# A change to a kernel

A Trainium2 kernel in Tile. Each change is traced through the code before it is run; then its result is given, and at the end why.

## The inputs

From the reference program:

~~~python
D_MODEL = 1024
BATCH = 1
SEQ = 1024
DEPTH = 1
DEC_BATCH = 8
DEC_SEQ = 8
PAST_LEN = 8192
PAGE_SIZE = 128
D_FF = 2816
POOL_WINDOWS = (2, 4, 8, 16)
N_POOL_GROUPS = 4
POOL_WIDTH = D_MODEL
POOL_GROUP = POOL_WIDTH // N_POOL_GROUPS
POOL_HIST = 16 - 1
SSD_EXPAND = 2
D_INNER = SSD_EXPAND * D_MODEL
SSD_HEAD_DIM = 64
N_SSD_HEADS = D_INNER // SSD_HEAD_DIM
N_SSD_GROUPS = 4
HEADS_PER_GROUP = N_SSD_HEADS // N_SSD_GROUPS
D_STATE = 128
CONV_WIDTH = 4
BC_DIM = N_SSD_GROUPS * D_STATE
CONV_DIM = D_INNER + 2 * BC_DIM
CHUNK = 128
N_BRANCHES = 2
IN_PROJ_DIM = POOL_WIDTH + D_INNER + CONV_DIM + N_SSD_HEADS + N_BRANCHES * D_MODEL
EPS = 1e-6
kernel_name = 'hybrid_pool_ssd_macaron_step'
~~~

The reference program's inputs, by name, type and shape:

~~~text
x_prompt: float32 [1, 1024, 1024]
x_sample: float32 [8, 8, 1024]
state_pool: float32 [1, 8, 15, 1024]
state_conv: float32 [1, 8, 3, 3072]
state_ssm: float32 [1, 8, 32, 64, 128]
norm_ffn1: float32 [1, 1024]
ffn1_w_in: float32 [1, 1024, 5632]
ffn1_w_out: float32 [1, 2816, 1024]
norm_mix: float32 [1, 1024]
w_in: float32 [1, 1024, 8224]
pool_w_group: float32 [1, 4, 256, 256]
pool_scale: float32 [1, 1024]
pool_w_out: float32 [1, 1024, 1024]
conv_w: float32 [1, 4, 3072]
conv_b: float32 [1, 3072]
dt_bias: float32 [1, 32]
a_log: float32 [1, 32]
d_skip: float32 [1, 32]
ssd_norm: float32 [1, 2048]
ssd_w_out: float32 [1, 2048, 1024]
w_o: float32 [1, 1024, 1024]
norm_ffn2: float32 [1, 1024]
ffn2_w_in: float32 [1, 1024, 5632]
ffn2_w_out: float32 [1, 2816, 1024]
norm_final: float32 [1024]
~~~

## The kernel

This version passes the check below. Parts that the changes do not touch are left out, as marked.

~~~python
from contextlib import ExitStack
import concourse.bass as bass
import concourse.tile as tile
from concourse import mybir
from concourse.masks import make_identity
from concourse._compat import with_exitstack
F32 = mybir.dt.float32
F32R = mybir.dt.float32r
I32 = mybir.dt.int32
AF = mybir.ActivationFunctionType
ALU = mybir.AluOpType
P = 128
D = 1024
KD = D // P
FF = 2816
NFF = FF // P
SEQ = 1024
NB, NT = 8, 8
NS = NB * NT
EPS = 1e-6
HIST = 15
CH = 128
NH, NG, HPG, HD, DS = 32, 4, 8, 64, 128
CONVD = 3072
OFF_U, OFF_Z, OFF_X, OFF_B, OFF_C = 0, 1024, 3072, 5120, 5632
OFF_DT, OFF_G0, OFF_G1 = 6144, 6176, 7200
HALVES = (0, 1)
NTOK = (512, 576)
PIECES = (((0, 512),), ((0, 288), (288, 576)), ((0, 256),), ((256, 576),))
HALF_OF = (0, 1, 1, 1)
NPAIR = (256, 288)
N_ACT, N_PAIR, N_BIG, N_PD = 42, 8, 3, 4
N_RAW, N_W = 6, 3
N_FX, N_S, N_PDF = 17, 4, 6
N_PLAIN, N_APART = (3, 2), 1
N_GATE = (6, 4)
PRODUCTS = (("1", 0), ("2", 1), ("6", 0), ("5", 2), ("7", 0), ("3", 2), ("4", 0))
N_FP = 4
STEP = (5.0, 3.8)
STEP_S = 1.0
POST, RIPE = 1.0, 3.0
GP = (1.5, 1.2)
HN_AT, HN_PACE = 25.0, 2.0
MP = 2.0
R_WAIT0 = 3.5
R_WAIT = 0.5
F_Y = 0.5
X1_AT = 4.0
T_AT, T_PACE = 2.0, 1.5
TURN_AT, CONST_AT = 60.0, 40.0
HP, HP_ST, HP_EV, HP_SC = 40, 0, 60, 80
SETS = (((0,), (1,), (2,), (3,)), ((0, 1), (2,), (3,)))
PART_AT, PART_W, PART_PACE = 20.0, 4.0, 3.0
@with_exitstack
def tile_hybrid_pool_ssd_macaron(
    ctx: ExitStack,
    tc: tile.TileContext,
    x_prompt, x_sample, state_pool, state_conv, state_ssm,
    norm_ffn1, ffn1_w_in, ffn1_w_out, norm_mix, w_in, pool_w_group, pool_scale, pool_w_out,
    conv_w, conv_b, dt_bias, a_log, d_skip, ssd_norm, ssd_w_out, w_o,
    norm_ffn2, ffn2_w_in, ffn2_w_out, norm_final,
    c_tri, c_strict, c_tri_s, c_strict_s, c_bsel, c_invcnt,
    y_prompt, y_sample, new_pool_p, new_conv_p, new_ssm_p, new_pool_s, new_conv_s, new_ssm_s,
):
    nc = tc.nc
    V, S, T, G = nc.vector, nc.scalar, nc.tensor, nc.gpsimd
    dma = nc.sync.dma_start
    cp = ctx.enter_context(tc.tile_pool(name="const", bufs=1))
    sp = ctx.enter_context(tc.tile_pool(name="work", bufs=2))
    dp = ctx.enter_context(tc.tile_pool(name="dram", bufs=1, space=bass.MemoryType.DRAM))
    uid = [0]
    def nm(s):
        uid[0] += 1
        return f"{s}_{uid[0]}"
    def act(shape=(P, 576), dt=F32, name="a"):
        return sp.tile(list(shape), dt, tag="act", bufs=N_ACT, name=nm(name))
    def pair(n, name="hl"):
        t = sp.tile([P, 2, 576], F32R, tag="pair", bufs=N_PAIR, name=nm(name))
        return t[:, 0, :n], t[:, 1, :n], t
    stage = {}
    def open_stage(name, npd):
        st = ExitStack()
        stage["p"] = st.enter_context(tc.tile_pool(name=name, bufs=2))
        stage["ps"] = st.enter_context(tc.tile_pool(name=name + "_psum", bufs=8, space=bass.MemoryType.PSUM))
        stage["npd"], stage["name"] = npd, name
        return st
    def big(dt=F32, name="b"):
        return stage["p"].tile([P, 4, 576], dt, tag="big", bufs=N_BIG, name=nm(name))
    def small(shape, name="s", bufs=2, dt=F32, pool=None):
        return (pool or stage["p"]).tile(list(shape), dt, tag=name, bufs=bufs, name=nm(name))
    def fx(dt=F32, name="x"):
        if stage["name"] == "mix":
            return act((P, 576), dt, name)
        return stage["p"].tile([P, 592], dt, tag="fx", bufs=N_FX, name=nm(name))
    def psum(tag="ps", name="ps"):
        npd = stage["npd"]
        return stage["ps"].tile([P, 512], F32, tag=tag, bufs=npd if tag == "pd" else 8 - npd, name=nm(name))
# ... lines 98 to 100 left out
        def __init__(self, gen, delay):
            self.gen, self.due, self.done = gen, pe[0] + delay, False
        def step(self):
            try:
                self.due = pe[0] + (next(self.gen) or 0.0)
            except StopIteration:
                self.done = True
                chains.remove(self)
    def start(gen, delay=0.0):
        c = Chain(gen, delay)
        chains.append(c)
        return c
    def later(delay, fn):
        def g():
            fn()
            return
            yield
        return start(g(), delay)
    def hold_back(d):
        for c in chains:
            c.due += d
    def finish(c):
        while not c.done:
            c.step()
    def tick():
        while chains:
            c = min(chains, key=lambda q: q.due)
            if c.due > pe[0]:
                return
            c.step()
    def mm(out, lhsT, rhs, start=True, stop=True, free=False):
        T.matmul(out, lhsT, rhs, start=start, stop=stop, skip_group_check=free)
        pe[0] += max(out.free_size(), 64) / 2400.0 * (1 if rhs.dtype == F32R else 4)
    def tr(out, in_, idn):
        T.transpose(out, in_, idn)
        pe[0] += 0.107
    def const(shape, src, name):
        t = cp.tile(list(shape), F32, tag=name, name=name)
        nc.scalar.dma_start(t, src)
        return t
    ident = cp.tile([P, P], F32, tag="ident", name="ident")
    make_identity(nc, ident)
    ones = cp.tile([P, P], F32, tag="ones", name="ones")
    G.memset(ones, 1.0)
    mhalf = cp.tile([P, 8], F32, tag="mhalf", name="mhalf")
    G.memset(mhalf, -0.5)
    rows = []
    def row_vec(src1d, n):
        rows.append((src1d, n))
        return sum(r[1] for r in rows[:-1])
# ... lines 151 to 161 left out
    cols = cp.tile([P, nr], F32, tag="cols", name="cols")
    def load_cols(lo_, hi_):
        rt = act((P, P), name="rows")
        at = 0
        for src, n in rows:
            if lo_ <= at < hi_:
                (dma if lo_ else nc.scalar.dma_start)(rt[at - lo_ : at - lo_ + n, :], src.rearrange("(k p) -> k p", p=P))
            at += n
        yield 8
        pt = psum("ps", "prow")
        tr(pt[:, : hi_ - lo_], rt[: hi_ - lo_, :], ident[: hi_ - lo_, : hi_ - lo_])
        V.tensor_copy(cols[:, lo_:hi_], pt[:, : hi_ - lo_])
    tri = cp.tile([P, P], F32, tag="tri", name="tri")
    strict = cp.tile([P, P], F32, tag="strict", name="strict")
    tri_s = cp.tile([NS, NS], F32, tag="tri_s", name="tri_s")
    strict_s = cp.tile([NS, NS], F32, tag="strict_s", name="strict_s")
    bsel = cp.tile([NS, NB], F32, tag="bsel", name="bsel")
    bsel3 = cp.tile([96, 4], F32, tag="bsel3", name="bsel3")
    invcnt = cp.tile([P, 16], F32, tag="invcnt", name="invcnt")
    dtb = cp.tile([NH, 1], F32, tag="dtb", name="dtb")
    Abc = cp.tile([P, NH], F32, tag="Abc", name="Abc")
    Dcol = cp.tile([P, 16], F32, tag="Dcol", name="Dcol")
    hp = [0]
    late = []
    def load_consts():
        yield from load_cols(nr0, nr1)
        yield from load_cols(nr1, nr)
        for t, src in ((tri, c_tri), (strict, c_strict), (tri_s, c_tri_s), (strict_s, c_strict_s), (bsel, c_bsel),
                       (invcnt, c_invcnt.partition_broadcast(P)), (dtb, dt_bias[0].rearrange("(h o) -> h o", o=1)),
                       (Abc, a_log[0].partition_broadcast(P))):
            hold(t, late[1][:1, 0, :1])
            dma(t, src)
        dsk = d_skip[0].rearrange("(q h) -> h q", h=2)
        for hh in range(2):
            hold(Dcol[hh * HD :], late[1][hh * HD : hh * HD + 1, 0, :1])
            dma(Dcol[hh * HD : (hh + 1) * HD, :], dsk[hh].partition_broadcast(HD))
        for i in range(3):
            hold(bsel3[i * 32 :], late[1][i * 32 : i * 32 + 1, 0, :1])
            dma(bsel3[i * 32 : (i + 1) * 32, :], c_bsel[0:32, 0:4])
        yield 12
        S.activation(Abc, Abc, AF.Exp)
        V.tensor_scalar_mul(Abc, Abc, -1.0)
    xspill = [[dp.tile([P, NTOK[h]], F32, tag=f"xs{h}_{m}", name=f"xspill{h}_{m}") for m in range(KD)] for h in HALVES]
    accd = [[dp.tile([P, NTOK[h]], F32, tag=f"ac{h}_{m}", name=f"accd{h}_{m}") for m in range(KD)] for h in HALVES]
    acs_d = [dp.tile([4, NH, CH], F32, tag=f"acsd{h}", name=f"acsd{h}") for h in HALVES]
    acs_sd = dp.tile([NH, NS], F32, tag="acssd", name="acssd")
    cd_sd = dp.tile([NH, NB], F32, tag="cdsd", name="cdsd")
    dtd_sd = dp.tile([NS, NH], F32, tag="dtdsd", name="dtdsd")
    def spill(name, n):
        return [[dp.tile([P, NTOK[h]], F32, tag=f"{name}{h}_{k}", name=f"{name}{h}_{k}") for k in range(n)] for h in HALVES]
    convd, zd, gd, dhd, dld = (spill(*a) for a in (("cv", 24), ("zd", 16), ("gd", 16), ("dh", KD), ("dl", KD)))
    xnd = [dp.tile([P, NTOK[0]], F32, tag=f"xn{k}", name=f"xnd{k}") for k in range(KD)]
    dtp = [dp.tile([P, 576], F32, tag=f"dtp{h}", name=f"dtp{h}") for h in HALVES]
    ahead = {}
    def hold(t, src):
        G.tensor_copy(t[:1, :1], src)
    def load_w(w, k0, nk, c0, ncol=P, behind=None, keep=False):
        if (k0, c0) in ahead:
            return ahead.pop((k0, c0))
        if (w.tensor.name, k0, c0) in parted:
            nth[0] += 1
            out = []
            for t, src in zip(("wh", "wl"), parted[w.tensor.name, k0, c0]):
                if nth[0] % 2:
                    o = sp.tile([P, 4 * P], F32, tag="wraw", bufs=N_RAW, name=nm(t)).bitcast(F32R)
                else:
                    o = sp.tile([P, 4 * P], F32R, tag=t, bufs=N_W, name=nm(t))
                o = o[:, : nk * P]
                dma(o.bitcast(F32), src)
                out.append(o.rearrange("p (k c) -> p k c", c=ncol))
            return tuple(out)
        raw, wh, wl = (sp.tile([P, 4 * P], d, tag=t, bufs=n, name=nm(t))[:, : nk * ncol]
                       for t, d, n in (("wraw", F32, N_RAW), ("wh", F32R, N_W), ("wl", F32R, N_W)))
        if behind is not None:
            hold(raw, behind)
        dma(raw.rearrange("p (k c) -> p k c", c=ncol),
            w[k0 * P : (k0 + nk) * P, c0 : c0 + ncol].rearrange("(k p) c -> p k c", p=P))
        with tc.high_priority(hp[0]):
            S.activation(wh, raw, AF.Copy)
            V.tensor_tensor(wl, raw, wh.bitcast(F32), op=ALU.subtract)
        if keep:
            to = [dp.tile([P, nk * P], F32, tag=nm("part"), name=nm("part")) for _ in range(2)]
            for a, b in zip(to, (wh, wl)):
                dma(a, b.bitcast(F32))
            parted[w.tensor.name, k0, c0] = to
        return wh.rearrange("p (k c) -> p k c", c=ncol), wl.rearrange("p (k c) -> p k c", c=ncol)
    parted, nth = {}, [0]
    def part(w, chunks, wait=PART_W, pace=PART_PACE):
        for k0, nk, c0 in chunks:
            t = fx(name="pr")[:, : nk * P]
            dma(t.rearrange("p (k c) -> p k c", c=P),
                w[k0 * P : (k0 + nk) * P, c0 : c0 + P].rearrange("(k p) c -> p k c", p=P))
            yield wait
            a = fx(F32R, "ph")[:, : nk * P]
            split(t, a, t.bitcast(F32R))
            to = [dp.tile([P, nk * P], F32, tag=nm("part"), name=nm("part")) for _ in range(2)]
            dma(to[0], a.bitcast(F32))
            dma(to[1], t)
            parted[w.tensor.name, k0, c0] = to
            yield pace
    def products(out, Wh, Wl, kk, cs, xs, k, nk):
        for ps_, (W, lo_) in enumerate(((Wh, False), (Wh, True), (Wl, False))):
            for (h, fh, fl), pts in zip(xs, out):
                X = (fl if lo_ else fh)[k]
                for pt, (a, b) in zip(pts, PIECES[h]):
                    mm(pt[:, : b - a], W[:, kk, cs], X[:, a:b],
                       start=(k == 0 and ps_ == 0), stop=(k == nk - 1 and ps_ == 2))
    def banks(xs, tag, name):
        return [[psum(tag, name) for _ in PIECES[x[0]]] for x in xs]
    def dense(w, rk0, nk, c0, xs, tag="pd", name="pd", keep=False):
        out = banks(xs, tag, name)
        for kb in range(0, nk, 4):
            n4 = min(4, nk - kb)
            wh, wl = load_w(w, rk0 + kb, n4, c0, keep=keep and xs[0][0] == 0)
            for kk in range(n4):
                products(out, wh, wl, kk, slice(0, P), xs, kb + kk, nk)
                tick()
        return out
    def dense2(w, rk0, c0, xs, tags=("pd", "pd"), name="pd"):
        wh, wl = load_w(w, rk0, 2, c0, 2 * P)
        for j in range(2):
            out = banks(xs, tags[j], name)
            for k in range(2):
                products(out, wh, wl, k, slice(j * P, (j + 1) * P), xs, k, 2)
            yield out
            tick()
    def split(src, hi, lo, scale=1.0):
        S.activation(hi, src, AF.Identity, scale=scale)
        if isinstance(scale, float) and scale == 1.0:
            V.tensor_tensor(lo, src, hi.bitcast(F32), op=ALU.subtract)
        else:
            V.scalar_tensor_tensor(lo, src, scale, hi.bitcast(F32), op0=ALU.mult, op1=ALU.subtract)
    def rsqrt(r, ss):
        G.tensor_tensor(r, ss, mhalf[: ss.shape[0], : ss.shape[1]], op=ALU.pow)
    def along(out, r, i, n=P):
        tr(out, r[:n, i : i + 1].broadcast_to([n, P]), ident[:n, :n])
    def rstd(tiles, h, count, out, pace=1.0):
        N = NTOK[h]
# ... lines 300 to 311 left out
        pt = psum("ps", "pss")
# ... lines 313 to 334 left out
        yield 1.5
    def scaled(out, pts, h, r):
        for pt, (a, b) in zip(pts, PIECES[h]):
            V.tensor_tensor(out[:, a:b], pt[:, : b - a], r[:, a:b], op=ALU.mult)
    def func(out, pts, h, f, scale=1.0):
        for pt, (a, b) in zip(pts, PIECES[h]):
            S.activation(out[:, a:b], pt[:, : b - a], f, scale=scale)
    def wino_weights(w, ka, kb, nk, ca, cb, raws=None):
        if raws is None:
            raws = wino_raw(w, ka, kb, nk, ca, cb)
        a11, a12, a21, a22 = raws
        def add(a, b, op, name):
            t = stage["p"].tile([P, 4 * P], F32, tag="wsum", bufs=N_S, name=nm(name))[:, : nk * P]
            with tc.high_priority(hp[0]):
                G.tensor_tensor(t, a, b, op=op)
            return t
        def parts(a):
            wh, wl = (sp.tile([P, 4 * P], F32R, tag=t, bufs=N_W, name=nm(t))[:, : nk * P] for t in ("wh", "wl"))
            with tc.high_priority(hp[0]):
                S.activation(wh, a, AF.Copy)
                V.tensor_tensor(wl, a, wh.bitcast(F32), op=ALU.subtract)
            return wh.rearrange("p (k c) -> p k c", c=P), wl.rearrange("p (k c) -> p k c", c=P)
        yield parts(a11)
        yield parts(a12)
        s1 = add(a21, a22, ALU.add, "s1")
        s2 = add(s1, a11, ALU.subtract, "s2")
        yield parts(s2)
        yield parts(s1)
        s3 = add(a11, a21, ALU.subtract, "s3")
        yield parts(s3)
        s4 = add(a12, s2, ALU.subtract, "s4")
        yield parts(s4)
        yield parts(a22)
    def wino_raw(w, ka, kb, nk, ca, cb):
        out = []
        for k0, c0 in ((ka, ca), (kb, ca), (ka, cb), (kb, cb)):
            raw = sp.tile([P, 4 * P], F32, tag="wraw", bufs=N_RAW, name=nm("wraw"))[:, : nk * P]
            dma(raw.rearrange("p (k c) -> p k c", c=P), w[k0 * P : (k0 + nk) * P, c0 : c0 + P].rearrange("(k p) c -> p k c", p=P))
            out.append(raw)
        return out
    def wino(weights, nk, xs, after, beside=True):
        banks = [[None] * 3 for _ in xs]
        for (p, b), (wh, wl) in zip(PRODUCTS, weights):
            for i, (h, X) in enumerate(xs):
                n = NPAIR[h]
                new = banks[i][b] is None
                if new:
                    banks[i][b] = psum("pd", "pw" + p)
                out = banks[i][b][:, :n]
                if h == 0 and beside:
                    both = banks[i][b].rearrange("p (a b) -> p a b", a=2)
                    for k in range(nk):
                        x = X[p][k]
                        mm(both, wh[:, k, :], x, start=new and k == 0, stop=False, free=True)
                        mm(out, wl[:, k, :], x[:, 0, :], start=False, stop=k == nk - 1, free=True)
                    after(p, i, banks[i])
                    tick()
                    continue
                for k in range(nk):
                    xh, xl = X[p][k] if h else (X[p][k][:, 0, :], X[p][k][:, 1, :])
                    for j, (W, x) in enumerate(((wh, xh), (wh, xl), (wl, xh))):
                        mm(out, W[:, k, :], x, start=new and k == 0 and j == 0, stop=k == nk - 1 and j == 2, free=True)
                after(p, i, banks[i])
                tick()
    def combine(h, xn, hi, lo, hl, X, pace):
        n = NPAIR[h]
        f, s_ = slice(0, n), slice(n, 2 * n)
# ... lines 402 to 405 left out
        def sub(out, a, b):
            G.tensor_tensor(out, a, b, op=ALU.subtract)
        def put(src, p, a=None, b=None):
            both = None
            if a is None:
                t = act((P, 576), F32R, "X")
                a, b = t[:, f], t[:, s_]
                both = t[:, : 2 * n].rearrange("p (a b) -> p a b", a=2)
            S.activation(a, src, AF.Copy)
            V.tensor_tensor(b, src, a.bitcast(F32), op=ALU.subtract)
            X[p].append((a, b) if h else both)
# ... lines 417 to 434 left out
    def ffn_in(wi, ff, xs):
        out = {}
        def after0(p, i, bk):
            A, B, C = bk
            n = NPAIR[0]
            f, s_ = slice(0, n), slice(n, 2 * n)
            if p == "1":
                out[i] = o = {"g": fx(name="g"), "t": fx(name="t"), "v": fx(name="v")}
                S.copy(o["t"][:, : 2 * n], A)
                return
            g, t, v = out[i]["g"], out[i]["t"], out[i]["v"]
            def halves(o, x):
                G.tensor_tensor(o, x[:, f], x[:, s_], op=ALU.add)
            if p == "2":
                V.tensor_tensor(g[:, : 2 * n], B, t[:, : 2 * n], op=ALU.add)
                halves(g[:, f], g)
                if len(xs) > 1:
                    S.activation(g[:, f], g[:, f], AF.Silu)
            elif p == "6":
                S.copy(v[:, : 2 * n], A)
                if len(xs) == 1:
                    tc.keep_in_program_order(S.activation(g[:, f], g[:, f], AF.Silu))
            elif p == "5":
                S.copy(t[:, : 2 * n], C)
            elif p == "7":
                V.tensor_tensor(t[:, : 2 * n], A, t[:, : 2 * n], op=ALU.add)
                halves(t[:, f], t)
            elif p == "3":
                V.tensor_tensor(v[:, : 2 * n], C, v[:, : 2 * n], op=ALU.add)
                halves(g[:, s_], v)
                S.activation(g[:, s_], g[:, s_], AF.Silu)
            else:
                S.copy(t[:, s_], A[:, s_])
                V.tensor_tensor(t[:, s_], A[:, f], t[:, s_], op=ALU.add)
                V.tensor_tensor(g[:, f], g[:, f], t[:, s_], op=ALU.mult)
                G.tensor_tensor(g[:, s_], g[:, s_], t[:, f], op=ALU.mult)
                dma(hdram[0][ff], g[:, : 2 * n])
        def after(p, i, bk):
            h = xs[i][0]
            if h == 0:
                return after0(p, i, bk)
            n = NPAIR[h]
            A, B, C = (b[:, :n] if b is not None else None for b in bk)
            if p == "1":
                t = fx(name="t")
                out[i] = o = {"g": fx(name="g"), "t1": t[:, :n], "t5": t[:, :n], "t2": t[:, n : 2 * n]}
                S.copy(o["t1"], A)
                return
            o = out[i]
            g1, g2 = o["g"][:, :n], o["g"][:, n : 2 * n]
            if p == "2":
                V.tensor_tensor(g1, B, o["t1"], op=ALU.add)
                S.activation(g1, g1, AF.Silu)
            elif p == "6":
                S.copy(o["t2"], A)
            elif p == "5":
                S.copy(o["t5"], C)
            elif p == "7":
                V.tensor_tensor(o["t5"], A, o["t5"], op=ALU.add)
            elif p == "3":
                V.tensor_tensor(g2, C, o["t2"], op=ALU.add)
                S.activation(g2, g2, AF.Silu)
            else:
                V.tensor_tensor(g1, g1, A, op=ALU.mult)
                G.tensor_tensor(g2, g2, o["t5"], op=ALU.mult)
                dma(hdram[h][ff], o["g"][:, : 2 * n])
        wino(wino_weights(wi, 0, 4, 4, ff * P, FF + ff * P), 4, xs, after)
    def ffn_in_plain(wi, ff, x):
        h = x[0]
        g = fx(name="g")
        pg, pu = banks([x], "pd", "pg")[0], banks([x], "pd", "pu")[0]
        for kb in (0, 4):
            ws = [load_w(wi, kb, 4, c0 + ff * P) for c0 in (0, FF)]
            for kk in range(4):
                for pts, (wh, wl) in zip((pg, pu), ws):
                    products([pts], wh, wl, kk, slice(0, P), [x], kb + kk, KD)
                    tick()
        func(g, pg, h, AF.Silu)
        for pt, (a, b) in zip(pu, PIECES[h]):
            V.tensor_tensor(g[:, a:b], g[:, a:b], pt[:, : b - a], op=ALU.mult)
        dma(hdram[h][ff], g[:, : NTOK[h]])
    def operands(prep, plain):
        X, behind = [{}, {}], []
        for h in HALVES:
            finish(prep[h][0])
            x = prep[h][1][0]
            gen = combine(h, x[3], x[1], x[2], x[4], X[h], T_PACE)
            def first(gen):
                for p in gen:
                    if p is None:
                        return
                    yield p
            c = start(first(gen), T_AT)
            plain(x[:3])
            behind.append(start(rest(c, gen)))
        for c in behind:
            finish(c)
        return X
    def ffn(wi, wo, prep, after, half=None, side=None):
        def plain(x):
            for ff in range(N_PLAIN[x[0]]):
                ffn_in_plain(wi, ff, x)
        X = operands(prep, plain)
        if side:
            side = start(side, PART_AT)
        for ff in range(N_PLAIN[1], N_PLAIN[0]):
            ffn_in(wi, ff, [(1, X[1])])
        for ff in range(N_PLAIN[0], NFF - N_APART):
            ffn_in(wi, ff, [(h, X[h]) for h in HALVES])
        for h in HALVES:
            for ff in range(NFF - N_APART, NFF):
                ffn_in(wi, ff, [(h, X[h])])
        if side:
            finish(side)
        for h in HALVES:
            N = NTOK[h]
            parts = [], []
            for k in range(NFF):
                own = k < 4 if h == 0 else not half and k >= NFF - 2
                if 4 <= k < 4 + N_PAIR and (h == 0 or half):
                    a, t, _ = pair(576, "hp")
                    t = t.bitcast(F32)
                else:
                    t, a = (fx(d, n_) if own else act((P, 576), d, n_) for d, n_ in ((F32, "hr"), (F32R, "hh")))
                t = t[:, :N]
                dma(t, hdram[h][k])
                split(t, a[:, :N], t.bitcast(F32R))
                parts[0].append(a)
                parts[1].append(t.bitcast(F32R))
            xt = []
            for ms in ((0, 1),) + tuple((m,) for m in range(2, KD)):
                po = [banks([(h,)], "pd", "po")[0] for _ in ms]
                for kb in range(0, NFF, 4):
                    n4 = min(4, NFF - kb)
                    for m, pts in zip(ms, po):
                        wh, wl = load_w(wo, kb, n4, m * P)
                        for kk in range(n4):
                            products([pts], wh, wl, kk, slice(0, P), [(h, *parts)], kb + kk, NFF)
                            tick()
                for m, pts in zip(ms, po):
                    x_ = fx(name="x")
                    dma(x_[:, :N], xspill[h][m])
                    for pt, (a, b) in zip(pts, PIECES[h]):
                        V.scalar_tensor_tensor(x_[:, a:b], pt[:, : b - a], 0.5, x_[:, a:b], op0=ALU.mult, op1=ALU.add)
                    xt.append(x_)
                if half and ms[-1] == KD // 2 - 1:
                    half(h, xt)
            after(h, xt)
    def rest(c, gen):
        finish(c)
        yield from gen
    hdram = [[dp.tile([P, NTOK[h]], F32, tag=f"hd{h}_{k}", name=f"hd{h}_{k}") for k in range(NFF)] for h in HALVES]
    def blocks_of(h):
        bl = [(x_prompt[0, (4 * h + i) * P : (4 * h + i + 1) * P, :], i * P, P) for i in range(4)]
        if h == 1:
            bl.append((x_sample.rearrange("b t d -> (b t) d"), 512, NS))
        return bl
    def load_x(h, out):
        N = NTOK[h]
        blocks = blocks_of(h)
        nb = len(blocks)
        ss = small((P, 4, 5), "xss", 2)
        if h == 1:
            G.memset(ss, 1.0)
        raws = []
        for src, _, c in blocks:
            raws.append([])
            for q in range(2):
                t = act((P, 512), name="xin")
                if h == 1:
                    hold(t, late[0][:1, 0, :1])
                dma(t[:c, :], src[:, q * 512 : (q + 1) * 512])
                raws[-1].append(t)
        late.append(ss)
        yield X1_AT if h else 0.2
        for i, (_, c0, c) in enumerate(blocks):
            for q in range(2):
                junk = act((P, 512), name="junk")
                S.activation(junk[:c], raws[i][q][:c], AF.Square, accum_out=ss[:c, q, i : i + 1])
            yield 0.5
        v = ss[:, 0, :nb]
# ... lines 616 to 621 left out
        for i, (_, c0, c) in enumerate(blocks):
# ... lines 623 to 660 left out
    def norm_parts(xt, h, gi, out, pace=1.0, away=None):
        N = NTOK[h]
# ... lines 663 to 679 left out
    prep1m = [None, None]
    def after1(h, xt):
        o = []
        if h == 0:
# ... lines 684 to 694 left out
    def mix_dt(h, xs):
        N = NTOK[h]
        nch = 4 + h
        n = nch * NH
        pd = dense(W, 0, KD, OFF_DT, xs, name="pdt")[0]
        dfm = fx(name="dfm")[:NH, :N]
        for pt, (a, b) in zip(pd, PIECES[h]):
# ... lines 702 to 766 left out
    uhist = cp.tile([P, KD, HIST], F32, tag="uhist", name="uhist")
    chist = cp.tile([P, 24, 3], F32, tag="chist", name="chist")
    W = w_in[0]
    BASE = {"c": OFF_X, "u": OFF_U, "z": OFF_Z, "g": OFF_G0}
    BEFORE = {"c": 3, "u": HIST, "z": 0, "g": 0}
    work, hists, poster, hurry = [], {}, [None], [False]
    def post(gen):
        work.append((pe[0] + RIPE, gen))
    def post_gate(h, i, x):
        S.activation(x, x, AF.Tanh, scale=0.5)
        dma(gd[h][i], x)
        yield POST
    def post_z(h, i, x):
        S.activation(x, x, AF.Silu)
        dma(zd[h][i], x)
        yield POST
    def post_conv(h, ct, raw, new):
        N = NTOK[h]
        t = fx(name="ct")
        parts = [(t[:, :512], lambda j: raw[:, j : j + 512])]
# ... lines 787 to 805 left out
    def post_u(h, k, raw, smp):
        N = NTOK[h]
# ... lines 808 to 851 left out
    def done(kind, i, h, raw):
        H, N = BEFORE[kind], NTOK[h]
# ... lines 854 to 878 left out
    def ct0(i):
        return 16 + i % 4 if i >= 16 else i // 2
# ... lines 881 to 904 left out
    def proj_pair(kind, ia, ib, xs):
        H, c0 = BEFORE[kind], BASE[kind]
# ... lines 907 to 914 left out
            def turn():
                for q, i in enumerate((ia, ib)):
                    smp = fx(name="urs")[:, :552].rearrange("p (q b r) -> p q b r", q=3, b=NB)
                    smp = [smp[:, q_] for q_ in range(3)]
                    pt = psum("ps", "puh")
                    tr(pt[:, :120], t[:120, q * P : (q + 1) * P], ident[:120, :120])
                    S.copy(smp[0][:, :, :HIST], pt[:, :120].rearrange("p (b r) -> p b r", r=HIST))
                    hists["u", i] = smp
            later(6.0, turn)
        def after(p, i, bk):
            h = xs[i][0]
            n = NPAIR[h]
            f, s_ = slice(0, n), slice(n, 2 * n)
            if p == "1":
                new = act if len(xs) == 1 else fx
                out[i] = {"a": new(name="ra"), "b": new(name="rb")}
            o = out[i]
            a, b = o["a"], o["b"]
            af, as_, bf, bs = a[:, H : H + n], a[:, H + n : H + 2 * n], b[:, H : H + n], b[:, H + n : H + 2 * n]
            A, B, C = bk
            with tc.high_priority(HP):
                leave(p, h, n, o, af, as_, bf, bs, A, B, C)
            if p == "3":
                done(kind, ia, h, a)
            elif p == "4":
                done(kind, ib, h, b)
        def leave(p, h, n, o, af, as_, bf, bs, *bk):
            A, B, C = (x[:, :n] if x is not None else None for x in bk)
# ... lines 943 to 957 left out
    def in_proj(prep):
        dts = []
        def plain(x):
            h = x[0]
            dts.append(mix_dt(h, [x]))
            for i in range(N_GATE[h]):
                pg = dense(W, 0, KD, OFF_G0 + i * P, [x], name="pg0")[0]
                t = fx(name="t0")
                func(t, pg, h, AF.Tanh, 0.5)
                dma(gd[h][i], t[:, : NTOK[h]])
        X = operands(prep, plain)
        both = [(h, X[h]) for h in HALVES]
        last = [False]
        def worker():
            while work or not last[0]:
                if work and (last[0] or hurry[0] or work[0][0] <= pe[0]):
                    yield from work.pop(0)[1]
                else:
                    yield 1.0
# ... lines 977 to 981 left out
        for g in range(NG):
            for kind, ia, ib in (("c", 16 + g, 20 + g), ("c", 4 * g, 4 * g + 1), ("c", 4 * g + 2, 4 * g + 3),
                                 ("u", 2 * g, 2 * g + 1), ("z", 4 * g, 4 * g + 1), ("z", 4 * g + 2, 4 * g + 3)):
                proj_pair(kind, ia, ib, both)
        ahead_d = [{}, {}]
        for h, k in ((0, 0), (0, 1), (1, 0), (1, 1), (0, 2), (0, 3)):
            ahead_d[h][k] = load_d(h, k)
        for i in range(N_GATE[1], N_GATE[0], 2):
            proj_pair("g", i, i + 1, both[1:])
        last[0] = True
        for c_ in dts + [split_so, c]:
            finish(c_)
        dma(new_pool_s[0, :, 0:7, :], state_pool[0, :, 8:HIST, :])
        return ahead_d
    def load_d(h, k):
        out = []
        for src in (dhd, dld):
            t = act((P, NTOK[h]), F32R, "d")
            dma(t.bitcast(F32), src[h][k])
            out.append(t)
        return out
    st = open_stage("ffn1", N_PDF)
    finish(start(load_cols(0, nr0)))
    prep1 = [(start(load_x(h, o)), o) for h, o in ((0, []), (1, []))]
    for _ in range(5):
        prep1[0][0].step()
    for kb in (0, 4):
        for c0 in (0, FF):
            ahead[kb, c0] = load_w(wi1, kb, 4, c0, behind=late[0][:1, 0, :1] if kb else None)
    prep1[1][0].step()
    def turn():
        for h in HALVES:
            yield from turn_x(h)
    start(turn(), TURN_AT)
    start(load_consts(), CONST_AT)
    hp[0] = HP
    out01 = [(kb, min(4, NFF - kb), m * P) for m in (0, 1) for kb in range(0, NFF, 4)]
    so_chunks = [(g * 4, 4, m * P) for g in range(NG) for m in range(KD)]
    def side():
        yield from part(ffn1_w_out[0], out01)
        yield from part(ffn2_w_in[0], [(kb, 4, c0 + ff * P) for ff in range(N_PLAIN[0]) for kb in (0, 4) for c0 in (0, FF)])
        yield from part(w_o[0], [(kb, 4, m * P) for m in range(KD) for kb in (0, 4)])
    ffn(wi1, ffn1_w_out[0], prep1, after1, side=side())
    ahead_d = in_proj(prep1m)
    st.close()
# ... lines 1027 to 1029 left out
    def reload(h):
        t = []
        for m in range(KD):
            x_ = act((P, NTOK[h]), name="xr")
            dma(x_, xspill[h][m])
            t.append(x_)
        return t
    def pool_branch():
        f = [([None] * KD, [None] * KD) for h in HALVES]
        d = ahead_d
        def fetch_d(gi):
            for h in HALVES:
                for k in (2 * gi, 2 * gi + 1):
                    if k not in d[h]:
                        d[h][k] = load_d(h, k)
        fetch_d(0)
        for gi in range(4):
            if gi < 3:
                fetch_d(gi + 1)
            wh, wl = load_w(wg[gi], 0, 2, 0, 2 * P)
            xs = [(h, *zip(*(d[h].pop(k) for k in (2 * gi, 2 * gi + 1)))) for h in HALVES]
            for j in range(2):
                m = gi * 2 + j
# ... lines 1053 to 1081 left out
    def spread(Bf, xs4):
        out = []
        for i in range(2):
            tok = slice(512 + 32 * i, 544 + 32 * i)
            xr = act((P, 5, 96), name="xr")
            S.copy(xr[:, :4, :].rearrange("p j (r t) -> p j r t", r=3), xs4[:, :, tok].unsqueeze(2).broadcast_to([P, 4, 3, 32]))
            S.copy(xr[:, 4, :].rearrange("p (r t) -> p r t", r=3), Bf[:, tok].unsqueeze(1).broadcast_to([P, 3, 32]))
            out.append(xr)
        return out
# ... lines 1091 to 1107 left out
    def ssd_a(h, g, c, Bf, Cf, xs4, dts, h0s):
        dt, acs, dtd, cd, cdp = dts
        smp = c == 4
        L = NS if smp else CH
# ... lines 1112 to 1170 left out
    UNITS = [(pr, bh) for bh in range(2) for pr in range(4)]
    def load_state(g, u):
        gp = g * 4 + u[0]
        t = act((P, 4, P), name="h0")
        dma(t, state_ssm[0, u[1] * 4 : u[1] * 4 + 4, 2 * gp : 2 * gp + 2].rearrange("b h p n -> (h p) b n"))
        return t
# ... lines 1177 to 1186 left out
            def turn(h0):
                pt = psum("ps", "ph0T")
                for b in range(4):
                    tr(pt[:, b * P : (b + 1) * P], h0[:, b, :], ident)
                hT = act((P, 4, P), name="h0T")
                S.copy(hT.rearrange("p b n -> p (b n)"), pt)
                return hT
# ... lines 1194 to 1228 left out
        py = psum("ps", "pyd")
# ... lines 1230 to 1290 left out
    def gating(h, g, y4, zs, out):
        N = NTOK[h]
# ... lines 1293 to 1310 left out
    def fetch(h, g):
        N = NTOK[h]
        Bf, Cf = (small((P, 576), "bc", 4)[:, :N] for _ in range(2))
        xs4 = big(name="xs4")
        dma(Bf, convd[h][16 + g])
        dma(Cf, convd[h][20 + g])
        for j in range(4):
            dma(xs4[:, j, :N], convd[h][4 * g + j])
        return Bf, Cf, xs4
# ... lines 1320 to 1334 left out
    def scan():
        todo = [(h, g) for h in HALVES for g in range(NG)]
        dts = [fetch_dts(0)]
        cur = fetch(*todo[0])
        for i, (h, g) in enumerate(todo):
            if (h, g) == (0, 1):
                dts.append(fetch_dts(1))
            nxt = fetch(*todo[i + 1]) if i + 1 < len(todo) else None
            yn, zs = [], []
            yield from ssd_group(h, g, *cur, dts[h], zs)
            gated[h, g] = start(gating(h, g, cur[2], zs, yn), GP[1]), yn
            cur = nxt
    cs = start(scan())
    cs.step()
    def scanned(h, g):
        while (h, g) not in gated:
            cs.step()
        finish(gated[h, g][0])
        return gated[h, g][1][0]
    def ynorm(h, gs):
        ys = [scanned(h, g) for g in gs]
        return h, sum((y[1] for y in ys), []), sum((y[2] for y in ys), [])
# ... lines 1357 to 1369 left out
    def merge(h, gs, acc):
        N = NTOK[h]
        t1 = [None] * KD
        merged = [0]
        def head():
            for m in range(KD):
                t1[m], ac = act((P, N), name="t1"), act((P, N), name="ac")
                dma(t1[m], gd[h][KD + m])
                dma(ac, accd[h][m])
                yield MP
                V.scalar_tensor_tensor(acc[m], t1[m], 1.0, acc[m], op0=ALU.add, op1=ALU.mult)
                G.tensor_tensor(acc[m], acc[m], ac, op=ALU.add)
                merged[0] += 1
# ... lines 1383 to 1399 left out
    def out_proj(h, mh, ml):
        N = NTOK[h]
        out = []
        for ms in ((0, 1),) + tuple((m,) for m in range(2, KD)):
# ... lines 1404 to 1423 left out
    prep2 = []
# ... lines 1425 to 1434 left out
        x1 = out_proj(h, *mhl)
# ... lines 1436 to 1442 left out
    parts = (prompt[:4], prompt[4:] + [sample])
    def turn_out(g, q, i, tag="ps"):
        h, _, c0, n = parts[g][i]
        pt = psum(tag, "ptf")
        for k in range(4):
            tr(pt[:n, k * P : (k + 1) * P], xf[g][q * 4 + k][:, c0 : c0 + n], ident)
        junk, t = fx(name="junk")[:, :512], act((P, 512), name="xtok")
        S.activation(junk[:n], pt[:n], AF.Square, accum_out=fss[g][:n, q, i : i + 1])
        V.tensor_tensor(t[:n], pt[:n], nfb[q][:n], op=ALU.mult)
        heads[g].append(t)
    def final_head(g):
        if not nfb:
            for q in range(2):
                nfb.append(act((P, 512), name="nfb"))
                dma(nfb[q], norm_final[q * 512 : (q + 1) * 512].partition_broadcast(P))
        fss.append(small((P, 4, 6), "fss", 2, pool=sp))
        if g == 1:
            G.memset(fss[g], 1.0)
        yield 1.0
        for i in range(len(parts[g])):
            turn_out(g, 0, i)
            yield 0.7 if g else 1.5
    def final(g):
        nb = len(parts[g])
        if g == 0:
            yield F_Y
        for i in range(nb):
            turn_out(g, 1, i, "pd" if g == 1 and i % 2 else "ps")
            if g == 0:
                yield F_Y
        ss = fss[g]
        V.tensor_tensor(ss[:, 0, :nb], ss[:, 0, :nb], ss[:, 1, :nb], op=ALU.add)
        V.tensor_scalar(ss[:, 0, :nb], ss[:, 0, :nb], 1.0 / D, EPS, op0=ALU.mult, op1=ALU.add)
        rsqrt(ss[:, 2, :nb], ss[:, 0, :nb])
        for i, (_, dst, c0, n) in enumerate(parts[g]):
            for q in range(2):
                t = heads[g][q * nb + i]
                if (2 * i + q) % 5 < 2:
                    S.activation(t[:n], t[:n], AF.Copy, scale=ss[:n, 2, i : i + 1])
                else:
                    V.tensor_scalar_mul(t[:n], t[:n], ss[:n, 2, i : i + 1])
                dma(dst[:, q * 512 : (q + 1) * 512], t[:n])
            if g == 0:
                yield 0.1
    fss = []
    heads = ([], [])
    fin = []
    xf = []
    def half2(g, xt):
        xf.append(xt)
        fin.append(start(final_head(g)))
    def after2(g, xt):
        finish(fin[-1])
        fin.append(start(final(g)))
    ffn(ffn2_w_in[0], ffn2_w_out[0], prep2, after2, half=half2, side=part(ffn2_w_out[0], out01))
    for c in fin:
        finish(c)
    st.close()
_INS = ['x_prompt', 'x_sample', 'state_pool', 'state_conv', 'state_ssm', 'norm_ffn1', 'ffn1_w_in',
        'ffn1_w_out', 'norm_mix', 'w_in', 'pool_w_group', 'pool_scale', 'pool_w_out', 'conv_w', 'conv_b',
        'dt_bias', 'a_log', 'd_skip', 'ssd_norm', 'ssd_w_out', 'w_o', 'norm_ffn2', 'ffn2_w_in',
        'ffn2_w_out', 'norm_final']
_OUTS = [((1, 1024, 1024), 'float32'), ((8, 8, 1024), 'float32'), ((1, 1, 15, 1024), 'float32'),
         ((1, 1, 3, 3072), 'float32'), ((1, 1, 32, 64, 128), 'float32'), ((1, 8, 15, 1024), 'float32'),
         ((1, 8, 3, 3072), 'float32'), ((1, 8, 32, 64, 128), 'float32')]
def _constants():
    import numpy as np
    i = np.arange(128)
    tri = (i[:, None] <= i[None, :]).astype(np.float32)
    strict = (i[:, None] > i[None, :]).astype(np.float32)
    j = np.arange(64)
    same = j[:, None] // 8 == j[None, :] // 8
    tri_s = (same & (j[:, None] <= j[None, :])).astype(np.float32)
    strict_s = (same & (j[:, None] > j[None, :])).astype(np.float32)
    bsel = (j[:, None] // 8 == np.arange(8)[None, :]).astype(np.float32)
    inv = (1.0 / np.arange(1, 17)).astype(np.float32)
    return {"tri": tri, "strict": strict, "tri_s": tri_s, "strict_s": strict_s, "bsel": bsel, "invcnt": inv}
def kernel(**inputs):
    import numpy as _np
    import concourse.bacc as _bacc
    import concourse.tile as _tile
    from concourse import mybir as _mybir
    from concourse.bass_utils import run_bass_kernel_spmd as _run
    nc = _bacc.Bacc("TRN2", target_bir_lowering=False, num_devices=1)
    arrays, args = {}, []
    named = [(n, _np.ascontiguousarray(inputs[n])) for n in _INS] + list(_constants().items())
    for name, a in named:
        arrays[f"in_{name}_dram"] = a
        args.append(nc.dram_tensor(f"in_{name}_dram", a.shape, _mybir.dt.from_np(a.dtype), kind="ExternalInput").ap())
    for i, (shape, dtype) in enumerate(_OUTS):
        dt = _mybir.dt.from_np(_np.dtype(dtype))
        args.append(nc.dram_tensor(f"out_{i}_dram", shape, dt, kind="ExternalOutput").ap())
# ... lines 1535 to 1539 left out
~~~

## The check

Each version is built for the chip and then run in the instruction-level simulator with its race detector on. The run must end, and the outputs must be finite and agree with the reference within bounds. A version can fail by a data race, a semaphore race, a deadlock, NaN or inf, wrong values, a read of memory that it has not written, or a refusal by the build. The simulator fills memory that was never written with NaN and refuses most reads of bytes that still belong to an earlier tile. Tile gives a tile its slot at its first write; tiles of one tag take their slots in the order in which the code first writes them, while other ready work may be reordered; a deadlock over slots is found when the kernel is built.

## Change 1, to the kernel above

~~~diff
--- before.py
+++ after.py
@@ -40,7 +40,7 @@
 STEP_S = 1.0
 POST, RIPE = 1.0, 3.0
 GP = (1.5, 1.2)
-HN_AT, HN_PACE = 25.0, 2.0
+HN_AT, HN_PACE = 3.0, 2.0
 MP = 2.0
 R_WAIT0 = 3.5
 R_WAIT = 0.5
@@ -51,6 +51,17 @@
 HP, HP_ST, HP_EV, HP_SC = 40, 0, 60, 80
 SETS = (((0,), (1,), (2,), (3,)), ((0, 1), (2,), (3,)))
 PART_AT, PART_W, PART_PACE = 20.0, 4.0, 3.0
+NKK, NQ, NA = NFF // 2, 272, 32
+ORDER2 = "2517436"
+BLOCKS2 = {"1": ((0, 0), (1, 1)), "2": ((0, 1), (1, 1)), "3": ((0, 0),), "4": ((1, 1),), "5": ((0, 0), (1, 0)),
+           "6": ((0, 1), (0, 0)), "7": ((1, 0), (1, 1))}
+MINUS2 = "67"
+INTO2 = {"1": ((0, 0, 1), (1, 1, 1)), "2": ((1, 0, 1), (1, 1, -1)), "3": ((0, 1, 1), (1, 1, 1)),
+         "4": ((0, 0, 1), (1, 0, 1)), "5": ((0, 0, -1), (0, 1, 1)), "6": ((1, 1, 1),), "7": ((0, 0, 1),)}
+IN_PAIRS = "214"
+LO_POOL = "36"
+X_AT, X_PACE = 5.0, 2.2
+SUM_PACE = 1.5
 @with_exitstack
 def tile_hybrid_pool_ssd_macaron(
     ctx: ExitStack,
@@ -468,7 +479,7 @@
                 V.tensor_tensor(t[:, s_], A[:, f], t[:, s_], op=ALU.add)
                 V.tensor_tensor(g[:, f], g[:, f], t[:, s_], op=ALU.mult)
                 G.tensor_tensor(g[:, s_], g[:, s_], t[:, f], op=ALU.mult)
-                dma(hdram[0][ff], g[:, : 2 * n])
+                produced(ff, 0, g)
         def after(p, i, bk):
             h = xs[i][0]
             if h == 0:
@@ -497,7 +508,7 @@
             else:
                 V.tensor_tensor(g1, g1, A, op=ALU.mult)
                 G.tensor_tensor(g2, g2, o["t5"], op=ALU.mult)
-                dma(hdram[h][ff], o["g"][:, : 2 * n])
+                produced(ff, h, o["g"])
         wino(wino_weights(wi, 0, 4, 4, ff * P, FF + ff * P), 4, xs, after)
     def ffn_in_plain(wi, ff, x):
         h = x[0]
@@ -513,6 +524,48 @@
         for pt, (a, b) in zip(pu, PIECES[h]):
             V.tensor_tensor(g[:, a:b], g[:, a:b], pt[:, : b - a], op=ALU.mult)
         dma(hdram[h][ff], g[:, : NTOK[h]])
+        produced(ff, h, g, True)
+    made, summing = {}, []
+    def produced(ff, h, g, spilled=False):
+        made[ff, h] = None if spilled else g
+        kk, odd = divmod(ff, 2)
+        if odd:
+            if h == 1:
+                dma(xq["5"][kk], g[:, NA : NA + 2 * NQ])
+        elif h == 0:
+            dma(xq["2"][kk][:, :512], g[:, :512])
+        else:
+            dma(xq["2"][kk][:, 512 : 512 + NA], g[:, :NA])
+        if odd and all((2 * kk + i, q) in made for i in range(2) for q in HALVES):
+            summing.append(start(sums(kk), SUM_PACE))
+    def sums(kk):
+        t = {}
+        for i in range(2):
+            for h in HALVES:
+                g = made.pop((2 * kk + i, h))
+                if g is None:
+                    g = fx(name="gr")
+                    dma(g[:, : NTOK[h]], hdram[h][2 * kk + i])
+                    yield 2.0
+                t[i, h] = g
+        e0, e1, o0, o1 = t[0, 0], t[0, 1], t[1, 0], t[1, 1]
+        a, s, b0, b1, n = slice(0, 512), slice(512, 512 + NA), slice(NA, NA + 512), slice(NA + 512, 2 * NA + 512), 2 * NQ
+        def both(p, out, x0, x1, y, op):
+            G.tensor_tensor(out[:, a], x0[:, a], y[:, b0], op=op)
+            G.tensor_tensor(out[:, s], x1[:, :NA], y[:, b1], op=op)
+            dma(xq[p][kk], out[:, :n])
+        both("6", fx(name="s6"), e0, e1, e1, ALU.add)
+        yield SUM_PACE
+        both("7", fx(name="s7"), o0, o1, o1, ALU.add)
+        yield SUM_PACE
+        both("1", fx(name="s1"), e0, e1, o1, ALU.add)
+        yield SUM_PACE
+        G.tensor_tensor(o0[:, a], o0[:, a], e0[:, a], op=ALU.subtract)
+        G.tensor_tensor(o0[:, s], o1[:, :NA], e1[:, :NA], op=ALU.subtract)
+        dma(xq["4"][kk], o0[:, :n])
+        yield SUM_PACE
+        G.tensor_tensor(e1[:, NA : NA + n], e1[:, NA : NA + n], o1[:, NA : NA + n], op=ALU.subtract)
+        dma(xq["3"][kk], e1[:, NA : NA + n])
     def operands(prep, plain):
         X, behind = [{}, {}], []
         for h in HALVES:
@@ -546,43 +599,94 @@
                 ffn_in(wi, ff, [(h, X[h])])
         if side:
             finish(side)
-        for h in HALVES:
-            N = NTOK[h]
-            parts = [], []
-            for k in range(NFF):
-                own = k < 4 if h == 0 else not half and k >= NFF - 2
-                if 4 <= k < 4 + N_PAIR and (h == 0 or half):
+        second(wo, after, half)
+    def second_weights(wo, p, kp, n2, m0):
+        raws = []
+        for x, y in BLOCKS2[p]:
+            raw = sp.tile([P, 4 * P], F32, tag="wraw", bufs=N_RAW, name=nm("wraw"))[:, : n2 * 2 * P]
+            c0 = (4 * y + m0) * P
+            dma(raw.rearrange("p (k c) -> p k c", c=2 * P),
+                wo.rearrange("(k t p) c -> p t k c", t=2, p=P)[:, x, kp : kp + n2, c0 : c0 + 2 * P])
+            raws.append(raw)
+        with tc.high_priority(hp[0]):
+            if len(raws) > 1:
+                s = stage["p"].tile([P, 4 * P], F32, tag="wsum", bufs=N_S, name=nm("ws"))[:, : n2 * 2 * P]
+                G.tensor_tensor(s, raws[0], raws[1], op=ALU.subtract if p in MINUS2 else ALU.add)
+            else:
+                s = raws[0]
+            wh, wl = (sp.tile([P, 4 * P], F32R, tag=t, bufs=N_W, name=nm(t))[:, : n2 * 2 * P] for t in ("wh", "wl"))
+            S.activation(wh, s, AF.Copy)
+            V.tensor_tensor(wl, s, wh.bitcast(F32), op=ALU.subtract)
+        return [t.rearrange("p (k c) -> p k c", c=2 * P) for t in (wh, wl)]
+    def second(wo, after, half):
+        X, C = {p: [] for p in ORDER2}, {}
+        n = 2 * NQ
+        def fetch_x(p, kks, pace):
+            for kk in kks:
+                if p in IN_PAIRS and kk < N_PAIR:
                     a, t, _ = pair(576, "hp")
                     t = t.bitcast(F32)
                 else:
-                    t, a = (fx(d, n_) if own else act((P, 576), d, n_) for d, n_ in ((F32, "hr"), (F32R, "hh")))
-                t = t[:, :N]
-                dma(t, hdram[h][k])
-                split(t, a[:, :N], t.bitcast(F32R))
-                parts[0].append(a)
-                parts[1].append(t.bitcast(F32R))
-            xt = []
-            for ms in ((0, 1),) + tuple((m,) for m in range(2, KD)):
-                po = [banks([(h,)], "pd", "po")[0] for _ in ms]
-                for kb in range(0, NFF, 4):
-                    n4 = min(4, NFF - kb)
-                    for m, pts in zip(ms, po):
-                        wh, wl = load_w(wo, kb, n4, m * P)
-                        for kk in range(n4):
-                            products([pts], wh, wl, kk, slice(0, P), [(h, *parts)], kb + kk, NFF)
+                    t, a = act((P, 576), F32, "hr"), act((P, 576), F32R, "hh")
+                dma(t[:, :n], xq[p][kk])
+                S.activation(a[:, :n], t[:, :n], AF.Identity)
+                (G if p in LO_POOL else V).tensor_tensor(t[:, :n].bitcast(F32R), t[:, :n], a[:, :n].bitcast(F32), op=ALU.subtract)
+                X[p].append((a, t.bitcast(F32R)))
+                yield pace
+        def residual(ms):
+            for m in ms:
+                for h in HALVES:
+                    C[m, h] = fx(name="x")
+                    dma(C[m, h][:, : NTOK[h]], xspill[h][m])
+                yield 1.0
+        def add(pt, m, side, c, sign):
+            if side:
+                to = [(1, NA + NQ * c, 0, NQ)]
+            else:
+                to = [(0, 0, 0, NQ)] if c == 0 else [(0, NQ, 0, NQ - NA), (1, 0, NQ - NA, NA)]
+            for h, at, of, w in to:
+                o = C[m, h][:, at : at + w]
+                V.scalar_tensor_tensor(o, pt[:, of : of + w], 0.5 * sign, o, op0=ALU.mult, op1=ALU.add)
+        finish(start(fetch_x(ORDER2[0], range(NKK - 1), 0.0)))
+        ahead = start(fetch_x(ORDER2[0], range(NKK - 1, NKK), 0.0))
+        for at, p in enumerate(ORDER2):
+            finish(ahead)
+            if at + 1 < len(ORDER2):
+                last = at + 2 == len(ORDER2)
+                ahead = start(fetch_x(ORDER2[at + 1], range(NKK), 1.6 if last else X_PACE), 14.0 if last else X_AT)
+            for m0 in (0, 2):
+                pts = [[psum("pd", "po") for _ in range(2)] for _ in range(2)]
+                for kp in range(0, NKK, 2):
+                    n2 = min(2, NKK - kp)
+                    W2 = second_weights(wo, p, kp, n2, m0)
+                    for j in range(2):
+                        for k in range(n2):
+                            xh, xl = X[p][kp + k]
+                            for i, (w, x) in enumerate(((0, xh), (0, xl), (1, xh))):
+                                for c in range(2):
+                                    mm(pts[j][c][:, :NQ], W2[w][:, k, j * P : (j + 1) * P], x[:, c * NQ : (c + 1) * NQ],
+                                       start=kp + k == 0 and i == 0, stop=kp + k == NKK - 1 and i == 2)
                             tick()
-                for m, pts in zip(ms, po):
-                    x_ = fx(name="x")
-                    dma(x_[:, :N], xspill[h][m])
-                    for pt, (a, b) in zip(pts, PIECES[h]):
-                        V.scalar_tensor_tensor(x_[:, a:b], pt[:, : b - a], 0.5, x_[:, a:b], op0=ALU.mult, op1=ALU.add)
-                    xt.append(x_)
-                if half and ms[-1] == KD // 2 - 1:
-                    half(h, xt)
-            after(h, xt)
+                    if at == 0 and kp == 2:
+                        while summing:
+                            finish(summing.pop())
+                        res = start(residual(range(4, KD) if m0 == 0 else range(4)))
+                if at == 0:
+                    finish(res)
+                with tc.high_priority(HP_EV):
+                    for j in range(2):
+                        for c in range(2):
+                            for y, side, sign in INTO2[p]:
+                                add(pts[j][c], 4 * y + m0 + j, side, c, sign)
+            if p == "4":
+                after(0, [C[m, 0] for m in range(KD)])
+            if p == "3" and half:
+                half(1, [C[m, 1] for m in range(KD)])
+        after(1, [C[m, 1] for m in range(KD)])
     def rest(c, gen):
         finish(c)
         yield from gen
+    xq = {p: [dp.tile([P, 2 * NQ], F32, tag=f"xq{p}_{k}", name=f"xq{p}_{k}") for k in range(NKK)] for p in ORDER2}
     hdram = [[dp.tile([P, NTOK[h]], F32, tag=f"hd{h}_{k}", name=f"hd{h}_{k}") for k in range(NFF)] for h in HALVES]
     def blocks_of(h):
         bl = [(x_prompt[0, (4 * h + i) * P : (4 * h + i + 1) * P, :], i * P, P) for i in range(4)]
@@ -1015,10 +1119,8 @@
     start(turn(), TURN_AT)
     start(load_consts(), CONST_AT)
     hp[0] = HP
-    out01 = [(kb, min(4, NFF - kb), m * P) for m in (0, 1) for kb in range(0, NFF, 4)]
     so_chunks = [(g * 4, 4, m * P) for g in range(NG) for m in range(KD)]
     def side():
-        yield from part(ffn1_w_out[0], out01)
         yield from part(ffn2_w_in[0], [(kb, 4, c0 + ff * P) for ff in range(N_PLAIN[0]) for kb in (0, 4) for c0 in (0, FF)])
         yield from part(w_o[0], [(kb, 4, m * P) for m in range(KD) for kb in (0, 4)])
     ffn(wi1, ffn1_w_out[0], prep1, after1, side=side())
@@ -1489,12 +1591,20 @@
     fin = []
     xf = []
     def half2(g, xt):
+        finish(fin[-1])
         xf.append(xt)
         fin.append(start(final_head(g)))
     def after2(g, xt):
+        if g == 0:
+            def whole():
+                xf.append(xt)
+                yield from final_head(0)
+                yield from final(0)
+            fin.append(start(whole(), 2.0))
+            return
         finish(fin[-1])
         fin.append(start(final(g)))
-    ffn(ffn2_w_in[0], ffn2_w_out[0], prep2, after2, half=half2, side=part(ffn2_w_out[0], out01))
+    ffn(ffn2_w_in[0], ffn2_w_out[0], prep2, after2, half=half2)
     for c in fin:
         finish(c)
     st.close()
~~~

### Trace

**Step 1. The diff in order.**
- Constants: `HN_AT` 25 to 3; `NKK`=11, `NQ`=272, `NA`=32, and the tables `ORDER2`, `BLOCKS2`, `INTO2`.
- `ffn_in`: both spills to `hdram` become `produced(...)`; `ffn_in_plain` keeps its spill and calls it too.
- `produced`, `sums`: DRAM tiles `xq`, tag `fx`, engine G.
- `ffn`: the loop per half becomes `second`, with `second_weights` (tags `wraw`, `wsum`, `wh`, `wl`), `fetch_x` (tags `pair`, `act`), `residual` (16 `fx` tiles) and `add` (tag `pd`).
- `xq` declared: 7 x 11 DRAM tiles [128, 544].
- `out01` and its two `part` uses removed; `half2` and `after2` reordered.

**Step 2. Are the products a valid block algorithm?** Call even and odd row blocks E and O. Side 0 is h0's 512 tokens plus h1[0:32]; side 1 is h1[32:576]. Both are 544 wide. `BLOCKS2` is (row parity, output half).
- "1": (W00+W11)(E0+O1), into (0,0) and (1,1).
- "2": (W01+W11)E0, into (1,0) plus and (1,1) minus.
- "3": W00(E1-O1), into (0,1) and (1,1).
- "4": W11(O0-E0), into (0,0) and (1,0).
- "5": (W00+W10)O1, into (0,0) minus and (0,1) plus.
- "6": (W01-W00)(E0+E1), into (1,1).
- "7": (W10-W11)(O0+O1), into (0,0).

For (0,0): 1+4-5+7 leaves W00·E0 + W10·O0. For (1,1): 1-2+3+6 leaves W01·E1 + W11·O1. For (0,1): 3+5 leaves W00·E1 + W10·O1. For (1,0): 2+4 leaves W01·E0 + W11·O0. `MINUS2 = "67"` matches the two subtractions.

**Step 3. Do the stored operands match?** "2" receives `g[:, :512]` of even h0 and `g[:, :NA]` of even h1 at 512:544. "5" receives odd h1 [32:576]. `both` adds `y[:, b0]`, columns 32:544, to h0, then `y[:, b1]`, columns 544:576, to `x1[:, :32]`. "4" overwrites `o0` after "7" has read it. Its second line writes `o0[:, 512:544]`, inside the 592-wide `fx` tile. "3" overwrites `e1[:, 32:576]` after "6", "1" and "4". All 544 columns of each `xq` tile are written.

**Step 4. Is any sum missed, or started before its inputs?**
- kk=0: plain makes (0,0), (1,0), (2,0), then (0,1), (1,1); the last call starts `sums(0)`, once. All four values are None, and `hdram` holds them because `ffn_in_plain` still spills.
- kk=1: (2,0) is None with `hdram[0][2]` written; (2,1), (3,0) and (3,1) are live tiles, with (3,1) last.
- kk=10: (20,0), (20,1), then the apart calls (21,0), (21,1).

Each pair ends on an odd `ff` of h1, so `if odd and all(...)` fires. Blocks that `ffn_in` no longer spills are never read from `hdram`.

**Step 5. Are `xq` reads early?** "2" and "5" are complete when `second` begins. "1" is fetched while product "5" runs. `while summing: finish(summing.pop())` stands at product "2", kp=2, earlier in the code. DRAM tiles are dependency-tracked, so the order reaches completion and also covers the rewrite in the second ffn.

**Step 6. Weights.** `"(k t p) c -> p t k c"` with t=2 gives row block 2k+x, which matches `divmod(ff, 2)`. Columns start at (4y+m0)·128 and are 256 wide. For kp=0, n2=2 fills 512 columns; for kp=10, n2=1 fills 256. A product needs at most two of six `wraw`, one of four `wsum`, and one each of `wh` and `wl`. G reads and writes SBUF only.

**Step 7. PSUM.** Each m0 takes four `pd` banks of 272 fp32, 1088 of 2048 bytes. Start is at kp+k=0, i=0 and stop at index 10, i=2, for each bank. No bank carries two groups, so one start cannot clear another's bits, the has_written hazard in the Trainium skill's PSUM page. The adds come before the next m0 in the code, so the next four allocations can be satisfied even if the second stage, whose opening is left out, grants only four.

**Step 8. Evacuation indices.** Side 0, c=0: h0[0:272]. c=1: h0[272:512] from bank columns 0:240, and h1[0:32] from 240:272. Side 1: h1[32:304] and h1[304:576]. Each `scalar_tensor_tensor` has one PSUM input. Its factor 0.5·sign is right, and the residual enters once, by DMA. Product "2" touches m 4 and 5 at m0=0 and 6 and 7 at m0=2. `residual(range(4, KD))` is finished before the first adds, and `range(4)` before the second.

**Step 9. Does `fx` deadlock at 17 slots?** During `ffn_in`: five work tiles, four held inputs, a few sum outputs and two for `part`, about 14. In `second` the sums are finished before `residual`, whose second call brings the live count to 16. One slot is left. In ffn2 the only visible user then is `junk`, one at a time, and 16+1=17 fits. In ffn1, `after1(0)` goes through `rstd` and `norm_parts`, partly left out; whether they hold two `fx` tiles at once cannot be seen. This remains open.

**Step 10. Does `act` deadlock at 42?** Product "2" uses 8 pairs and 6 `act`; "5" 22; "1" 6; "7" 22; "4" 6; "3" 22; "6" 22. The critical overlap is "3" with "6": 44, plus two `nfb` in ffn2. Prefetch of "6" starts at 14 µs with pace 1.6. Product "3" lasts 264 matmuls x 0.113, about 30 µs, and its second pass starts near 15. The tiles at kk=9 come near 28.4, after many last reads of "3". The delays in `whole` sum to roughly 12 µs, so its eight `xtok` tiles are gone well before kk=9. A late chain is only forced by `finish(ahead)` after all matmuls of "3". This overlap drains.

**Step 11. Are pairs free?** "2", "1" and "4" use eight each with a pairless product between. After "4" no `fetch_x` uses pairs, so outputs of `after1(0)` can take them.

**Step 12. Are results handed over before they are final?** Side 0 needs 1, 2, 4, 5 and 7, all done at `if p == "4"`. Later products "3" and "6" add only to side 1, in h1. After "3", rows m 0 to 3 of h1 are final, and `final_head(1)` reads only q=0. "6" completes m 4 to 7 before `after(1, ...)`. `half2` runs `finish(fin[-1])` first, so `xf[0]`, `fss[0]` and `nfb` exist before group 1 appends.

**Step 13. Is the low part on G legal?** `(G if p in LO_POOL else V)` writes a float32r view in SBUF for "3" and "6". Both inputs are SBUF. The Trainium skill does not say how a Pool write treats float32r; an unrounded low part would change the result only minutely.

**Step 14. Weighing.** No certain fault appears. The riskiest new access is the read of `xq` operands made by delayed chains, closed by `while summing: finish(summing.pop())`. The residual risk is an `fx` deadlock in the unseen norm code beside 16 live residual tiles, then the float32r output on G. The forecast is a pass.

Verdict before the run: it passes the check (chance of passing: 79 in 100).

### Result

The version passed the check. It also gave the right result on a Trainium2 chip.

## Why change 1 passed

A near version produced NaN or inf:

~~~text
NonfiniteError: xq2_10_284 has 69632 nan elements, 100%
~~~

From that version to this one:

~~~diff
--- before.py
+++ after.py
@@ -525,9 +525,16 @@
             V.tensor_tensor(g[:, a:b], g[:, a:b], pt[:, : b - a], op=ALU.mult)
         dma(hdram[h][ff], g[:, : NTOK[h]])
-        produced(ff, h, None)
+        produced(ff, h, g, True)
     made, summing = {}, []
-    def produced(ff, h, g):
-        made[ff, h] = g
+    def produced(ff, h, g, spilled=False):
+        made[ff, h] = None if spilled else g
         kk, odd = divmod(ff, 2)
+        if odd:
+            if h == 1:
+                dma(xq["5"][kk], g[:, NA : NA + 2 * NQ])
+        elif h == 0:
+            dma(xq["2"][kk][:, :512], g[:, :512])
+        else:
+            dma(xq["2"][kk][:, 512 : 512 + NA], g[:, :NA])
         if odd and all((2 * kk + i, q) in made for i in range(2) for q in HALVES):
             summing.append(start(sums(kk), SUM_PACE))
@@ -548,7 +555,4 @@
             G.tensor_tensor(out[:, s], x1[:, :NA], y[:, b1], op=op)
             dma(xq[p][kk], out[:, :n])
-        dma(xq["2"][kk][:, a], e0[:, a])
-        dma(xq["2"][kk][:, s], e1[:, :NA])
-        dma(xq["5"][kk], o1[:, NA : NA + n])
         both("6", fx(name="s6"), e0, e1, e1, ALU.add)
         yield SUM_PACE
~~~

`second` reads `xq["2"][10]` almost at once: after `fetch_x(ORDER2[0], range(NKK - 1), 0.0)`, the remaining trip is forced by `finish(ahead)` before product "2" issues a matmul. `sums(10)` is only queued, with delay `SUM_PACE` = 1.5, when `produced(21, 1, ...)` returns. The line that forces it, `finish(summing.pop())`, comes after kp=2 of that product.

The near version wrote "2" inside `sums`, at `dma(xq["2"][kk][:, a], e0[:, a])` and the line below it. The read of `xq["2"][10]` therefore stood ahead of its write in the code. Tile orders accesses by the order in which the code makes them, so the read found unwritten DRAM. The message fits: `xq2_10`, 69632 = 128 x 544 NaN elements, 100%.

Here `produced` issues `dma(xq["2"][kk][:, :512], g[:, :512])` at (20, 0) and the 32 columns 512:544 at (20, 1). `xq["5"][10]` is written at (21, 1). Both precede `second` in code order. The other five operands may stay in the delayed chain: "1" is fetched first, during product "5", after `while summing` has run.

The deciding rule comes from the code and the message: a delayed generator's write must be traced before the read.

The trace in hindsight. The forecast was right. Step 5 decided it: "2" and "5" complete when `second` begins, the rest drained by `while summing`. It asserts the first half without quoting the writes in `produced`; step 3 gives their ranges. Step 14 names only the drain line, which guards five of the seven operands, not the one the near version broke.

Recounted: 264 x 0.113 is about 30, kk=9 falls at 14 + 9 x 1.6 = 28.4, and 22 + 22 = 44.

The pass settles step 9's `fx` doubt, left to partly unseen norm code, step 10's `act` estimate and step 7's unseen stage opening. The chip run, with the right result, settles the float32r output on G in step 13.

To carry over. When a change moves writes into delayed generators, find for each buffer the first read in traced order, last index included, and check that the write or a forced finish of its generator stands before it.
